# A change to a kernel

A Trainium2 kernel in Tile. Each change is traced through the code before it is run; then its result is given, and at the end why.

## The inputs

From the reference program:

~~~python
D_MODEL = 1024
BATCH = 1
SEQ = 2048
DEPTH = 2
N_MEM = 256
HEAD_DIM = 64
EPS = 1e-6
A_HEADS = 8
A_WIDTH = A_HEADS * HEAD_DIM
CHUNK = 128
POOL_WINDOWS = (2, 4, 8, 16)
B_GROUPS = len(POOL_WINDOWS)
B_GROUP_DIM = 128
B_WIDTH = B_GROUPS * B_GROUP_DIM
C_Q_HEADS = 8
C_KV_HEADS = 2
C_GROUP = C_Q_HEADS // C_KV_HEADS
C_Q_WIDTH = C_Q_HEADS * HEAD_DIM
C_KV_WIDTH = C_KV_HEADS * HEAD_DIM
WINDOW = 128
BLOCK = 128
D_WIDTH = 512
CONV_WIDTH = 31
M_HEADS = 4
M_WIDTH = M_HEADS * HEAD_DIM
OUT_WIDTH = A_WIDTH + B_WIDTH + M_WIDTH
EVEN_SIZES = (A_WIDTH, A_WIDTH, A_WIDTH, B_WIDTH, B_WIDTH, M_WIDTH, M_WIDTH)
ODD_SIZES = (C_Q_WIDTH, C_KV_WIDTH, C_KV_WIDTH, C_Q_WIDTH, D_WIDTH, D_WIDTH, D_WIDTH, M_WIDTH, M_WIDTH)
EVEN_IN = sum(EVEN_SIZES)
ODD_IN = sum(ODD_SIZES)
N_EVEN = (DEPTH + 1) // 2
N_ODD = DEPTH // 2
kernel_name = "hybrid_gmlp_pool_swa_conv_memory_trunk"
_first_inputs = setup_inputs
_narrow_inputs = setup_inputs
~~~

The reference program's inputs, by name, type and shape:

~~~text
x: float32 [1, 2048, 1024]
mem: float32 [1, 256, 1024]
norm_g: float32 [2, 1024]
mem_norm_g: float32 [1024]
w_mem_kv: float32 [2, 1024, 512]
m_qnorm: float32 [2, 64]
m_knorm: float32 [2, 64]
w_in_even: float32 [1, 1024, 3072]
w_out_even: float32 [1, 1280, 1024]
a_ln_g: float32 [1, 512]
a_ln_b: float32 [1, 512]
a_ws: float32 [1, 8, 128, 128]
a_bs: float32 [1, 8, 128]
b_w: float32 [1, 4, 128, 128]
b_scale: float32 [1, 512]
w_in_odd: float32 [1, 1024, 3328]
w_out_odd: float32 [1, 1280, 1024]
c_qnorm: float32 [1, 64]
c_knorm: float32 [1, 64]
c_sink: float32 [1, 8]
d_dw: float32 [1, 31, 512]
d_dw_b: float32 [1, 512]
d_ln_g: float32 [1, 512]
d_ln_b: float32 [1, 512]
d_pw: float32 [1, 512, 512]
~~~

## The kernel

This version passes the check below. Parts that the changes do not touch are left out, as marked.

~~~python
from contextlib import ExitStack, contextmanager
import numpy as np
import concourse.bass as bass
import concourse.tile as tile
from concourse import mybir
from concourse.masks import make_identity
from concourse._compat import with_exitstack
F32 = mybir.dt.float32
F32R = mybir.dt.float32r
AF = mybir.ActivationFunctionType
ALU = mybir.AluOpType
AX = mybir.AxisListType
ET = mybir.EngineType
PSUM = bass.MemoryType.PSUM
P = 128
S = 2048
D = 1024
TB = 512
NB = S // TB
NT = TB // P
KC = D // P
EPS = 1e-6
NEG = -1e30
AHEAD = 400
TAPS = 31
HALO = TAPS - 1
WINDOWS = (2, 4, 8, 16)
_KEPT = (("ng0", 8), ("ng1", 8), ("alng", 4), ("dwb", 4), ("dlg", 4), ("dlb", 4), ("sink", 8),
         ("upp", P), ("turned", P), ("invc", 64), ("bones", 2))
_ONCE = (("mg", 8), ("alnb", 4), ("bsc", 4), ("dw", 4 * TAPS), ("mq0", 64), ("mk0", 64), ("mq1", 64), ("mk1", 64),
         ("cq", 64), ("ck", 64))
_COLS = {}
def _layout(which, parts):
    off = 0
    for name, n in parts:
        _COLS[name] = (which, off, off + n)
        off += n
    return off
_NKEPT = _layout(0, _KEPT)
_NONCE = _layout(1, _ONCE)
@with_exitstack
def trunk(ctx: ExitStack, tc: tile.TileContext, x, mem, par, par1, wkv, w_v, w_cm0, w_kvc, w_cm1, w_o0, w_o1, awt, bw, dpw, abse, out):
    nc = tc.nc
    V, A, G, T = nc.vector, nc.scalar, nc.gpsimd, nc.tensor
    big = ctx.enter_context(tc.tile_pool(name="big", bufs=1))
    mov = ctx.enter_context(tc.tile_pool(name="mov", bufs=1))
    wp = ctx.enter_context(tc.tile_pool(name="wp", bufs=3))
    pp_ = ctx.enter_context(tc.tile_pool(name="pp", bufs=1))
    const = ctx.enter_context(tc.tile_pool(name="const", bufs=1))
    rp = ctx.enter_context(tc.tile_pool(name="rp", bufs=2))
    sb = ctx.enter_context(tc.tile_pool(name="sb", bufs=1))
    sm = ctx.enter_context(tc.tile_pool(name="sm", bufs=2))
    ps = ctx.enter_context(tc.tile_pool(name="ps", bufs=1, space=PSUM))
    def bank(tag, bufs):
        return ps.tile([P, TB], F32, tag=tag, name=tag, bufs=bufs)
    spare = [0, False]
    def mm_bank():
        spare[0] += 1
        return bank("cv", 1) if spare[1] and spare[0] % 3 == 0 else bank("mm", 2)
    def tr_bank():
        return bank("tr", 4)
    def sc_bank():
        return bank("tr", 4)
    def pv_bank():
        return bank("pv", 1)
    def short(dt=F32):
        return pp_.tile([P, TB + 14], dt, tag="u2", name="u2", bufs=4)
    def half(tag, bufs, dt=F32):
        pool = mov if tag in ("yh", "yl", "q") else sb
        return pool.tile([P, TB], dt, tag=tag, name=tag, bufs=bufs)
    def small(tag, n):
        return sm.tile([P, n], F32, tag=f"s{n}", name=tag, bufs={1: 6, 2: 6, 4: 8, 6: 2, 8: 10, 16: 4, 32: 2}[n])
    pc = const.tile([P, _NKEPT], F32, name="pc")
    once = sb.tile([P, D], F32, tag="row", name="once", bufs=4)
    def par_of(name):
        t, a, b = _COLS[name]
        return (pc, once)[t][:, a:b]
    ident = const.tile([P, P], F32, name="ident")
    make_identity(nc, ident)
    nhalf = const.tile([P, 8], F32, name="nhalf")
    V.memset(nhalf, -0.5)
    ones = const.tile([P, P], F32, name="ones")
    V.memset(ones, 1.0)
    xtail = const.tile([P, 4, HALO], F32, name="xtail")
    V.memset(xtail, 0.0)
    @contextmanager
    def behind(*engines):
        with ExitStack() as st:
            for e in engines:
                traced = reversed(nc.cur_bb.bb.instructions)
                st.enter_context(tc.issue_after(next(i for i in traced if i.engine == e)))
            yield
    def after_last(e):
        return tc.issue_after(next(i for i in reversed(nc.cur_bb.bb.instructions) if i.engine == e))
    def hi_of(hi, raw):
        return A.copy(hi, raw)
    def lo_of(eng, lo, raw, hi):
        eng.tensor_tensor(lo, raw, hi.bitcast(F32), op=ALU.subtract)
    def mm3(out, lh, ll, rh, rl, first, last):
        T.matmul(out, lhsT=lh, rhs=rh, start=first, stop=False)
        T.matmul(out, lhsT=lh, rhs=rl, start=False, stop=False)
        T.matmul(out, lhsT=ll, rhs=rh, start=False, stop=last)
    def together(first, *made):
        for m in made:
            tc.add_manual_dep(first.ins, m.ins.name, mybir.DependencyInfo(
                mybir.DependencyClass.Sync, mybir.DependencyReason.DATA), reason="together")
    turns, share = [0], [3]
    halves, hold = {}, []
    def wslot(src, n=1024, eng=None, key=None, raw=None):
        w = wp.tile([P, 2, 1024], F32R, tag="w", name="w", bufs=4)[:, :, :n]
        hi, lo = w[:, 0], w[:, 1]
        if key in halves:
            nc.sync.dma_start(w.bitcast(F32), halves[key])
            return hi, lo
        if raw is None:
            raw = rp.tile([P, 1024], F32, tag="wr", name="wr", bufs=2)[:, :n]
        nc.sync.dma_start(raw, src)
        hi_of(hi, raw)
        turns[0] += 1
        with hold.pop() if hold else ExitStack():
            lo_of(eng or (V if turns[0] % share[0] == 0 else G), lo, raw, hi)
        if key:
            halves[key] = tc.dram_tile([P, 2, n], F32, name="w_" + "_".join(map(str, key)))
            nc.sync.dma_start(halves[key], w.bitcast(F32))
        return hi, lo
    def view(pair, pat, **kw):
        return [t.rearrange(pat, **kw) for t in pair]
    def rsq(tag, src, n, mul):
        t = small(tag + "a", n)
        if mul is None:
            V.tensor_scalar(t, src, EPS, None, op0=ALU.add)
        else:
            V.tensor_scalar(t, src, mul, EPS, op0=ALU.mult, op1=ALU.add)
        r = small(tag + "b", n)
        G.tensor_tensor(r, t, nhalf[:, :n], op=ALU.pow)
        return r
    def square_sum(srcs, n_buf=1):
        bufs = []
        for _ in range((n_buf + 2) // 2):
            t = p_tile().rearrange("p a b -> p (a b)")
            bufs += [t[:, :TB], t[:, TB:]]
        total, bufs = bufs[0], bufs[1:]
        for i, src in enumerate(srcs):
            sq = bufs[i % n_buf] if i else total
            A.activation(sq, src, AF.Square)
            if i:
                (V if n_buf > 1 else G).tensor_tensor(total, total, sq, op=ALU.add)
        return total, bufs[0]
    def token_scale(sums, width):
        total, free = sums
        n = width // P
        pb = tr_bank()
        for t in range(n):
            for c in range(0, TB, width):
                T.matmul(pb[:, 2 * t:2 * t + 2], lhsT=total[:, c + t * P:c + (t + 1) * P], rhs=ones[:, :2],
                         start=(c == 0), stop=(c + width == TB))
        r = rsq("nrs", pb[:, 0:2 * n:2], n, 1.0 / D)
        diag = free[:, :width]
        V.tensor_tensor(diag.rearrange("p (t c) -> p t c", c=P), ident.unsqueeze(1).to_broadcast([P, n, P]),
                        r.unsqueeze(2).to_broadcast([P, n, P]), op=ALU.mult)
        return diag, r
    def spread(diag, width):
        pb = tr_bank()[:, :width]
        T.matmul(pb, lhsT=ones, rhs=diag, start=True, stop=True)
        return pb
    def scaled(src, gain, r):
        V.scalar_tensor_tensor(src, src, gain, r, op0=ALU.mult, op1=ALU.mult)
    def xn_tile():
        return [big.tile([P, KC, TB], F32R, tag=t, name=t, bufs=1) for t in ("xnh", "xnl")]
    sgu_d = tc.dram_tile([P, 12 * P], F32, name="sgu_d")
    def sgu_tile():
        t = sb.tile([P, 15 * P], F32, tag="kt", name="sgu", bufs=1)[:, :12 * P]
        w3 = t.rearrange("p (h t) -> p h t", t=P)
        return t, w3[:, :8], w3[:, 8:]
    bsc = const.tile([P, 4], F32, name="bsc")
    dwh = const.tile([P, 4, TAPS], F32, name="dwh")
    nsink = const.tile([P, 8], F32, name="nsink")
    gk = const.tile([P, 64], F32, name="gk")
    htail = const.tile([P, 4, HALO], F32, name="htail")
    ktail = const.tile([P, 4, P], F32R, name="ktail")
    vtail = const.tile([P, P], F32, name="vtail")
    mkv = [tc.dram_tile([2, P, TB], F32, name=f"mkv{l}") for l in range(2)]
    def prep_even():
        nc.sync.dma_start(once[:, :_NONCE], par1)
        t, wt, abias = sgu_tile()
        nc.sync.dma_start(wt, awt)
        nc.sync.dma_start(abias, abse)
        for h in range(8):
            G.affine_select(out=wt[:, h, :], in_=wt[:, h, :], pattern=[[1, P]], base=0,
                            channel_multiplier=-1, compare_op=ALU.is_ge, fill=0.0)
        pb = tr_bank()
        for h in range(8):
            T.matmul(pb[64 * (h % 2):64 * (h % 2) + 64, (h // 2) * P:(h // 2 + 1) * P],
                     lhsT=ones[:, :64], rhs=wt[:, h, :], start=True, stop=True)
        for i in range(4):
            V.scalar_tensor_tensor(
                abias[:, i, :], pb[:, i * P:(i + 1) * P], par_of("alnb")[:, i:i + 1],
                abias[:, i, :], op0=ALU.mult, op1=ALU.add)
        V.tensor_scalar(bsc, par_of("bsc"), 0.5, None, op0=ALU.mult)
        nc.sync.dma_start(sgu_d, t)
        return wt, abias
    def prep_odd():
        V.tensor_scalar(dwh.rearrange("p a b -> p (a b)"), par_of("dw"), 0.5, None, op0=ALU.mult)
        V.tensor_scalar(nsink, par_of("sink"), -1.0, None, op0=ALU.mult)
        V.tensor_tensor(gk, par_of("cq"), par_of("ck"), op=ALU.mult)
        V.memset(htail, 0.0)
        V.tensor_copy(ktail, htail.rearrange("p a b -> p (a b)")[:, :1].unsqueeze(2).to_broadcast([P, 4, P]))
        V.memset(vtail, 0.0)
    def mem_start():
        hx = sb.tile([P, 4, HALO + TB], F32, tag="hx", name="hx", bufs=1).rearrange("p a b -> p (a b)")
        nc.sync.dma_start(hx[:, :2 * D], mem)
        return hx, square_sum([hx[:, c * TB:(c + 1) * TB] for c in range(4)])
    def mem_norm(hx, diag):
        memt = [[pp_.tile([P, 4, 256], F32R, tag="p", name="p", bufs=4) for _ in range(2)] for _ in range(2)]
        m3 = hx[:, :2 * D].rearrange("p (k m) -> p k m", k=KC)
        r = spread(diag, 256)
        for k in range(KC):
            scaled(m3[:, k, :], par_of("mg")[:, k:k + 1], r)
        for j in range(2):
            src = m3[:, 4 * j:4 * j + 4, :]
            hi_of(memt[0][j], src)
            lo_of(V, memt[1][j], src, memt[0][j])
        return memt
    def prep_mem(memt):
        for l in range(2):
            gm = sb.tile([P, P], F32, tag="kn", name="kn", bufs=2)[:, :64]
            V.tensor_tensor(gm, par_of(f"mq{l}"), par_of(f"mk{l}"), op=ALU.mult)
            kv = sb.tile([P, 2, 2, 256], F32, tag="pt", name="kv", bufs=2)
            pbs = [mm_bank() for _ in range(2)]
            for j in range(4):
                wh, wl = view(wslot(wkv[l, j]), "p (k n) -> p k n", k=2)
                for k in (2 * j, 2 * j + 1):
                    for mt in range(2):
                        ms = slice(mt * P, (mt + 1) * P)
                        mm3(pbs[mt], memt[0][k // 4][:, k % 4, ms], memt[1][k // 4][:, k % 4, ms],
                            wh[:, k % 2, :], wl[:, k % 2, :], k == 0, k == KC - 1)
            for mt in range(2):
                A.copy(kv[:, 1, mt, :], pbs[mt][:, 256:])
                mem_keys(gm, mt, pbs[mt][:, :256], kv[:, 0])
            nc.sync.dma_start(mkv[l].rearrange("a p m -> p a m"), kv.rearrange("p a b m -> p a (b m)"))
    def mem_keys(gm, mt, pb, dst):
        sq = short()
        A.activation(sq[:, :256], pb, AF.Square)
# ... lines 244 to 250 left out
        V.tensor_tensor(kv3, kv3, gm.unsqueeze(1).to_broadcast([P, 4, 64]), op=ALU.mult)
        tb = tr_bank()
        for c in range(2):
            T.transpose(tb[:, c * P:(c + 1) * P], kn[:, c * P:(c + 1) * P], ident)
        A.copy(dst.rearrange("p c (t m) -> p c t m", t=2)[:, :, mt, :], tb[:, :256].rearrange("p (c m) -> p c m", c=2))
    lowr, high = slice(0, 64), slice(64, 128)
    def stack_keys(dst, src):
        for g, rows in enumerate((lowr, high)):
            for to in (lowr, high):
                A.copy(dst[to, g], src[rows])
            for to in (lowr, high):
                lo_of(V, dst[to, 2 + g], src[rows], dst[rows, g])
    def stack_queries(pb):
        qq = [half("q", 8, F32R) for _ in range(2)]
        for g, (rows, other) in enumerate(((lowr, high), (high, lowr))):
            A.copy(qq[g][rows], pb[rows])
            lo_of(V, qq[g][other], pb[rows], qq[g][rows])
        return qq
    def score(out, q, g, cols, keys):
        T.matmul(out, lhsT=q[g][:, cols], rhs=keys[:, g], start=True, stop=False)
        T.matmul(out, lhsT=q[g][:, cols], rhs=keys[:, 2 + g], start=False, stop=True)
    bg = []
    def pump(n):
        for _ in range(n):
            if bg:
                bg.pop(0)()
    def proj(xn, w_cm, unit, after=None):
        wh, wl = view(wslot(w_cm[unit], key=("cm", int(w_cm is w_cm1), unit)), "p (k c) -> p k c", k=KC)
        pb = mm_bank()
        for k in range(KC):
            with tc.issue_after(after.ins) if after and k == 0 else ExitStack():
                mm3(pb, wh[:, k, :], wl[:, k, :], xn[0][:, k, :], xn[1][:, k, :], k == 0, k == KC - 1)
        pump(2)
        return pb
    def finish(y):
        hi = half("yh", 4, F32R)
        lo = half("yl", 4, F32R)
        done[0] = hi_of(hi, y)
        lo_of(G, lo, y, hi)
        return hi, lo
    def gate(st, w_cm, unit, after=None):
        pb = proj(st["xn"], w_cm, unit, after)
        th = short()
        A.activation(th[:, :TB], pb, AF.Tanh, scale=0.5)
        y = half("gt", 8)
        V.scalar_tensor_tensor(y, th[:, :TB], 1.0, pb, op0=ALU.add, op1=ALU.mult)
        return y
    def query_steps(st, w_cm, units, heads, tag):
        qs = []
        n_u = len(units)
        r = small(tag, NT * heads).rearrange("p (t h) -> p t h", t=NT)
        def step(n, u):
            pb = proj(st["xn"], w_cm, u)
            qs.append(stack_queries(pb))
            sq = short()
            A.activation(sq[:, :TB], pb, AF.Square)
            sp = pv_bank()[:, :2 * NT]
            for tt in range(NT):
                T.matmul(sp[:, 2 * tt:2 * tt + 2], lhsT=sq[:, tt * P:(tt + 1) * P], rhs=par_of("bones"),
                         start=True, stop=True)
            t = small("qss", 2 * NT)
            V.tensor_scalar(t, sp, 64 * EPS, None, op0=ALU.add)
            G.tensor_tensor(r[:, :, n:n + n_u + 1:n_u], t.rearrange("p (t g) -> p t g", t=NT),
                            nhalf[:, :2 * NT].rearrange("p (t g) -> p t g", t=NT), op=ALU.pow)
        return (qs, r), [lambda n=n, u=u: step(n, u) for n, u in enumerate(units)]
    def queries(st, w_cm, units, heads, tag):
        q, steps = query_steps(st, w_cm, units, heads, tag)
        for f in steps:
            f()
        return q
    def p_tile():
        return pp_.tile([P, 4, 256], F32, tag="p", name="p", bufs=4)
    def weigh(p, rd):
        for h in range(4):
            G.tensor_scalar(p[:, h, :], p[:, h, :], rd[:, h:h + 1], 1.0, op0=ALU.mult, op1=ALU.mult)
    def turn(p):
        pt = sb.tile([P, 2, 4, P], F32, tag="pt", name="pt", bufs=2)
        made = []
        for m in range(2):
            tb = tr_bank()
            for h in range(4):
                T.transpose(tb[:, h * P:(h + 1) * P], p[:, h, m * P:(m + 1) * P], ident)
            dst = pt[:, m].rearrange("p h t -> p (h t)")
            made.append(A.copy(dst, tb) if m == 0 else V.tensor_copy(dst, tb))
        return pt, made
    def mem_scores(km, qs, qr, tt):
        p = p_tile()
        mx = small("mmx", 4)
        banks = [sc_bank() for _ in range(2)]
        for n in range(2):
            for hh in range(2):
                score(banks[hh][:, n * 256:(n + 1) * 256], qs[n], hh, slice(tt * P, (tt + 1) * P), km[:, :, n, :])
        for hh in range(2):
            V.tensor_reduce(mx[:, 2 * hh:2 * hh + 2], banks[hh].rearrange("p (n m) -> p n m", n=2), axis=AX.X, op=ALU.max)
        nb = small("mnb", 4)
        V.scalar_tensor_tensor(nb, mx, -1.0, qr[:, tt, :], op0=ALU.mult, op1=ALU.mult)
        den = small("mde", 4)
        for h in range(4):
            A.activation(p[:, h, :], banks[h // 2][:, (h % 2) * 256:(h % 2) * 256 + 256], AF.Exp,
                         bias=nb[:, h:h + 1], scale=qr[:, tt, h:h + 1], accum_out=den[:, h:h + 1])
        rd = small("mrd", 4)
        V.reciprocal(rd, den)
        weigh(p, rd)
        return p
    def mem_values(ys, vm, p, tt):
        pt, made = turn(p)
        pv = pv_bank()
        with tc.high_priority(offset=AHEAD):
            for n in range(2):
                for i, mt in enumerate((1, 0)):
                    for g in range(2):
                        mm = T.matmul(
                                 pv[64 * g:64 * g + 64, n * P:(n + 1) * P],
                                 lhsT=vm[:, mt, (2 * n + g) * 64:(2 * n + g + 1) * 64], rhs=pt[:, mt, 2 * g + n, :],
                                 start=(i == 0), stop=(i == 1), skip_group_check=True)
                        if n + i + g == 0:
                            together(mm, *made)
        for n in range(2):
            yv = ys[n][:, tt * P:(tt + 1) * P]
            V.scalar_tensor_tensor(yv, pv[:, n * P:(n + 1) * P], 0.5, yv, op0=ALU.mult, op1=ALU.mult)
    def load_mem(l):
        km = sb.tile([P, 4, 2, 256], F32R, tag="km", name="km", bufs=1)
        vm = sb.tile([P, 2, 256], F32, tag="vm", name="vm", bufs=1)
        t = short()[:, :TB]
        nc.sync.dma_start(t, mkv[l][0])
        nc.sync.dma_start(vm.rearrange("p a b -> p (a b)"), mkv[l][1])
        stack_keys(km, t.rearrange("p (c m) -> p c m", c=2))
        return km, vm
    def memory(l, q, ys, fill):
        qs, qr = q
        km, vm = load_mem(l)
        ps_ = [None] * NT
        for tt in range(NT + 1):
            if tt < NT:
                ps_[tt] = mem_scores(km, qs, qr, tt)
            if tt > 0:
                mem_values(ys, vm, ps_[tt - 1], tt - 1)
            if tt < NT:
                fill(tt)
        return [finish(y) for y in ys]
    paced, rate, done = [], [1], [None]
    class Norm:
        def __init__(self, src, gains, in_odd, n_buf=1, between=None):
            self.gains, self.xs = gains, []
            parts = [sb.tile([P, D], F32, tag="pt", name="x", bufs=2) for _ in range(2)]
            if in_odd:
                hx = sb.tile([P, 4, HALO + TB], F32, tag="hx", name="hx", bufs=1).rearrange("p a b -> p (a b)")
                parts += [hx[:, :D], hx[:, D:2 * D]]
            else:
                parts += [p_tile().rearrange("p a b -> p (a b)") for _ in range(2)]
            for j, r in enumerate(parts):
                nc.sync.dma_start(r, src[j])
                self.xs += [r[:, :TB], r[:, TB:]]
                if between:
# ... lines 405 to 407 left out
        def split_raw(self):
            hi = [half(t, 4, F32R) for t in ("yh", "yl") for _ in range(4)]
            lo = [half("q", 8, F32R) for _ in range(KC)]
            bufs = [p_tile().rearrange("p a b -> p (a b)") for _ in range(2)]
            bufs = [b[:, c:c + TB] for b in bufs for c in (0, TB)]
            for k in range(KC):
                g = self.gains[:, k:k + 1]
                A.activation(hi[k], self.xs[k], AF.Identity, scale=g)
                V.scalar_tensor_tensor(lo[k], self.xs[k], g, hi[k].bitcast(F32), op0=ALU.mult, op1=ALU.subtract)
                sq = bufs[1 + k % 3] if k else bufs[0]
                A.activation(sq, self.xs[k], AF.Square)
                if k:
                    V.tensor_tensor(bufs[0], bufs[0], sq, op=ALU.add)
            self.total = bufs[0], bufs[1]
            return hi, lo
        def measure(self):
            self.diag, self.r = token_scale(self.total, TB)
        def scale(self):
            r = spread(self.diag, TB)
            paced.extend(lambda k=k: scaled(self.xs[k], self.gains[:, k:k + 1], r) for k in range(KC))
        def bring(self):
            self.rb = spread(self.diag, TB)
        def scale_split(self):
            xn = xn_tile()
            r = self.rb
            for k in range(KC):
                t = short()[:, :TB]
                V.scalar_tensor_tensor(t, self.xs[k], self.gains[:, k:k + 1], r, op0=ALU.mult, op1=ALU.mult)
                hi_of(xn[0][:, k, :], t)
                lo_of((G, V)[k % 2], xn[1][:, k, :], t, xn[0][:, k, :])
            return xn
        def split(self):
            flush()
            xn = xn_tile()
            def one(k):
                hi_of(xn[0][:, k, :], self.xs[k])
                lo_of(G, xn[1][:, k, :], self.xs[k], xn[0][:, k, :])
            rate[0] = 3
            paced.extend(lambda k=k: one(k) for k in range(KC))
            return xn
    def pace(after):
        with tc.issue_after(after.ins), tc.issue_after(done[0].ins):
            for f in paced[:rate[0]]:
                f()
        del paced[:rate[0]]
    def flush():
        for f in paced:
            f()
        paced.clear()
    def out_steps(st, first, ys):
        rows = st["rows"]
        w_o = w_o1 if st["odd"] else w_o0
# ... lines 460 to 462 left out
        def step(u):
            q, c = divmod(u, per)
            if q not in ws:
                ws[q] = view(wslot(w_o[first + q], key=("o", int(st["odd"]), first + q)), "p (u k n) -> p u k n", u=per, k=n)
            wh, wl = ws[q]
            pb = mm_bank()
            for k in range(n):
                mm3(pb, wh[:, c, k, :], wl[:, c, k, :], ys[k][0], ys[k][1], k == 0, k == n - 1)
            pump(2)
            row = rows[u // 2][:, (u % 2) * TB:(u % 2 + 1) * TB]
            add = V.tensor_tensor(row, pb, row, op=ALU.add)
            pace(add)
        return [lambda u=u: step(u) for u in range(KC)]
    def project_out(st, first, ys):
        for f in out_steps(st, first, ys):
            f()
    def start_rows(st, src):
        st["rows"] = [sb.tile([P, D], F32, tag="row", name="row", bufs=4) for _ in range(4)]
        for j in range(4):
            nc.sync.dma_start(st["rows"][j], src[j])
    def store_rows(st, dst):
        for j in range(4):
            if st["last"] and j == 3:
                for cs in (slice(0, TB), slice(TB, D)):
                    nc.sync.dma_start(dst[j][:, cs], st["rows"][j][:, cs])
            else:
                nc.sync.dma_start(dst[j], st["rows"][j])
    def pool_windows(st, df_, g):
        hx, b, w = st["hx"], st["b"], WINDOWS[g]
        pb = proj(st["xn"], w_cm0, 8 + g)
# ... lines 493 to 512 left out
    def pool_map(st, g, df, wb):
        y = gate(st, w_cm0, 12 + g)
        hi = short(F32R)[:, :TB]
        lo = short(F32R)[:, :TB]
        hi_of(hi, df)
        lo_of(V, lo, df, hi)
        pv = tr_bank()
        mm3(pv, wb[0][:, g, :], wb[1][:, g, :], hi, lo, True, True)
        V.scalar_tensor_tensor(y, pv, bsc[:, g:g + 1], y, op0=ALU.mult, op1=ALU.mult)
        return finish(y)
    def sgu(st, i, xhs, wt, abias):
        y = gate(st, w_cm0, 4 + i)
        pv = pv_bank()
# ... lines 526 to 532 left out
        V.scalar_tensor_tensor(
            t1.rearrange("p (c t) -> p c t", c=NT), pv.rearrange("p (c t) -> p c t", c=NT),
            par_of("alng")[:, i:i + 1], abias[:, i, :].unsqueeze(1).to_broadcast([P, NT, P]),
            op0=ALU.mult, op1=ALU.add)
        V.tensor_tensor(y, t1, y, op=ALU.mult)
        pb = proj(st["xn"], w_cm0, i)
        last = V.scalar_tensor_tensor(y, pb, 0.5, y, op0=ALU.mult, op1=ALU.mult)
        y = finish(y)
        pace(last)
        return y
    def even(st, ahead):
        b, xn = st["b"], st["xn"]
        if b:
            t, wt, abias = sgu_tile()
            nc.sync.dma_start(t, sgu_d)
        xhs = [half("xc", 4) for _ in range(NT)]
        src = [[t[:, k, :] for k in range(KC)] for t in xn] if xn else lead_raw
        pbs = [bank(*t) for t in (("mm", 2), ("mm", 2), ("tr", 4), ("tr", 4))] if b == 0 else [tr_bank() for _ in range(NT)]
        for j in range(4):
            if b:
                with behind(ET.DVE):
                    w = wslot(w_v[j], key=("v", j))
            else:
                w = first_v[j]
                if j == 3:
                    lead.measure()
                    hold.extend(after_last(ET.Pool) for _ in range(2))
            wh, wl = view(w, "p (k n) -> p k n", k=2)
            for k in (2 * j, 2 * j + 1):
                if b == 0 and k == 7:
                    lead.bring()
                for tt in range(NT):
                    ts = slice(tt * P, (tt + 1) * P)
                    with behind(ET.PE) if b == 0 and k >= 6 and tt == 0 else ExitStack():
                        mm3(pbs[tt], src[0][k][:, ts], src[1][k][:, ts], wh[:, k % 2, :], wl[:, k % 2, :],
                            k == 0, k == KC - 1)
        r = None
        if not xn:
            r = lead.r
            xn = st["xn"] = lead.scale_split()
        for tt in range(NT):
            if r is not None:
                A.activation(xhs[tt], pbs[tt], AF.Identity, scale=r[:, tt:tt + 1])
            else:
                A.copy(xhs[tt], pbs[tt])
            standard(xhs[tt], xhs[tt])
        if b == 0:
            with behind(ET.PE, ET.SP, ET.Pool, ET.DVE, ET.Activation):
                wt, abias = prep_even()
                prep_odd()
            with behind(ET.PE, ET.Pool, ET.DVE, ET.Activation):
                mx, total = mem_start()
            diag, _ = token_scale(total, 256)
        q = queries(st, w_cm0, (16, 17), 4, "qm")
        if b == 0:
            memt = mem_norm(mx, diag)
        gm = [gate(st, w_cm0, 18 + n) for n in range(2)]
        if b == 0:
            prep_mem(memt)
        start_rows(st, x[b])
        hx = st["hx"] = sb.tile([P, 4, HALO + TB], F32, tag="hx", name="hx", bufs=1)
        V.tensor_copy(hx[:, :, :HALO], xtail)
        df = [None] * 4
        ym = memory(0, q, gm, lambda tt: pool_windows(st, df, tt))
        nx = ahead()
        wb = view(wslot(bw, TB, key=("bw",)), "p (g d) -> p g d", g=4)
        yb = [pool_map(st, g, df[g], wb) for g in range(3)]
        project_out(st, 8, ym)
        yb.append(pool_map(st, 3, df[3], wb))
        ya = [sgu(st, 0, xhs, wt, abias)]
        steps = out_steps(st, 4, yb)
        for f in steps[:4]:
            f()
        with behind(ET.PE):
            nx.measure()
        for f in steps[4:]:
# ... lines 609 to 617 left out
    def standard(pb, xh):
        bs = small("bst", 6)
        V.bn_stats(bs, pb)
        ag = small("bag", 2)
        V.bn_aggr(ag, bs)
        r = rsq("ars", ag[:, 1:2], 1, None)
        V.tensor_scalar(xh, pb, ag[:, 0:1], r, op0=ALU.subtract, op1=ALU.mult)
        return xh
    def glu_gate(st, u):
        pb = proj(st["xn"], w_cm1, 12 + u)
        th = st["th"] = short()
        A.activation(th[:, :TB], pb, AF.Tanh, scale=0.5)
    def glu(st, u):
        hx, th = st["hx"], st["th"]
        pa = proj(st["xn"], w_cm1, 8 + u)
        V.scalar_tensor_tensor(hx[:, u, HALO:], th[:, :TB], 1.0, pa, op0=ALU.add, op1=ALU.mult)
        V.tensor_copy(htail[:, u, :], hx[:, u, TB:])
        cv = half("xc", 4)
        st["conv"].append(cv)
        acc = bank("cv", 1)
        def tap(k):
            dst = cv if k == TAPS - 1 else acc
            src = hx[:, u, k:k + TB]
            w = dwh[:, u, k:k + 1]
            if k == 0:
                V.tensor_scalar(dst, src, w, par_of("dwb")[:, u:u + 1], op0=ALU.mult, op1=ALU.add)
            else:
                V.scalar_tensor_tensor(dst, src, w, acc, op0=ALU.mult, op1=ALU.add)
        bg.extend(lambda k=k: tap(k) for k in range(TAPS))
    def keys(st):
        xn, kt, va = st["xn"], st["kt"], st["va"]
        ws = [view(wslot(w_kvc[q], key=("kvc", q)), "p (k n) -> p k n", k=4) for q in range(2)]
        for tt in range(NT):
            pb = mm_bank()
            ts = slice(tt * P, (tt + 1) * P)
            for k in range(KC):
                wh, wl = ws[k // 4]
                mm3(pb[:, :256], xn[0][:, k, ts], xn[1][:, k, ts], wh[:, k % 4, :], wl[:, k % 4, :],
                    k == 0, k == KC - 1)
            pump(2)
            ss = small("kss", 2)
            sq = short()
            for h in range(2):
                A.activation(sq[:, h * 64:h * 64 + 64], pb[:, h * 64:h * 64 + 64], AF.Square, accum_out=ss[:, h:h + 1])
            A.copy(va[:, 1 + tt, :], pb[:, P:2 * P])
            r = rsq("krs", ss, 2, 1.0 / 64)
            kn = sb.tile([P, P], F32, tag="kn", name="kn", bufs=2)
            for h in range(2):
                V.scalar_tensor_tensor(kn[:, h * 64:h * 64 + 64], pb[:, h * 64:h * 64 + 64], r[:, h:h + 1], gk,
                                       op0=ALU.mult, op1=ALU.mult)
            tb = tr_bank()
            T.transpose(tb[:, :P], kn, ident)
            stack_keys(kt[:, :, P + tt * P:P + (tt + 1) * P], tb[:, :P])
        V.tensor_copy(ktail, kt[:, :, TB:].bitcast(F32))
        V.tensor_copy(vtail, va[:, NT, :])
    def odd(st, ahead):
        b, xn = st["b"], st["xn"]
        start_rows(st, h1[b])
        hx = sb.tile([P, 4, HALO + TB], F32, tag="hx", name="hx", bufs=1)
        V.tensor_copy(hx[:, :, :HALO], htail)
        kt = sb.tile([P, 4, P + TB], F32R, tag="kt", name="kt", bufs=1)
        va = sb.tile([P, NT + 1, P], F32, tag="va", name="va", bufs=1)
        V.tensor_copy(kt[:, :, :P], ktail.bitcast(F32))
        V.tensor_copy(va[:, 0, :], vtail)
        st.update(hx=hx, kt=kt, va=va, conv=[])
# ... lines 683 to 687 left out
        gm = []
        fills += fq + [lambda n=n: gm.append(gate(st, w_cm1, 22 + n)) for n in range(2)]
        def run(k):
            for _ in range(k):
                if fills:
                    fills.pop(0)()
        km, vm = load_mem(1)
        cq, gc, gd, yc, steps = [], [], [], [], []
        pc, pm = {}, {}
        def do_query():
            cq.append(queries(st, w_cm1, (0, 1, 2, 3), 8, "qc"))
        def do_gates(k):
            for _ in range(k):
                gc.append(gate(st, w_cm1, 4 + len(gc)))
        def end_c():
            yc.extend(finish(y) for y in gc)
            steps.extend(out_steps(st, 0, yc))
        for ev in _SEQ.split():
            k = int(ev[1:] or 0)
            if ev[0] == "f":
                run(k)
            elif ev[0] == "q":
                do_query()
            elif ev[0] == "g":
                do_gates(k or 4)
            elif ev[0] == "S":
                pc[k] = swa_scores(st, cq[0], k)
            elif ev[0] == "V":
                last = swa_values(st, gc, pc.pop(k), k)
            elif ev[0] == "d":
                gd += [gate(st, w_cm1, 16 + u, last) for u in range(k)]
            elif ev[0] == "e":
                end_c()
            elif ev[0] == "s":
                pm[k] = mem_scores(km, qm[0], qm[1], k)
            elif ev[0] == "v":
                mem_values(gm, vm, pm.pop(k), k)
            elif ev[0] == "o":
                for _ in range(k):
                    if steps:
                        steps.pop(0)()
        run(len(fills))
        for f in steps:
            f()
        ym = [finish(y) for y in gm]
        gd.append(gate(st, w_cm1, 18))
        pump(len(bg))
        nx = ahead()
        xhs = conv_norm(st)
        gd.append(gate(st, w_cm1, 19))
        if nx:
            nx.measure()
        hd = conv_swish(st, xhs)
        project_out(st, 8, ym)
        if nx:
            nx.scale()
        rate[0] = 2
        yd = conv_mix(st, hd, gd)
        if nx:
            st["next"] = nx.split()
        project_out(st, 4, yd)
        flush()
        store_rows(st, out[b])
    def swa_scores(st, q, tt):
        qs, qr = q
        kt = st["kt"]
        start = st["b"] == 0 and tt == 0
        pp = p_tile().rearrange("p a (b c) -> p (a b) c", c=P)
        mx = small("cmx", 8)
        upp = par_of("upp").bitcast(mybir.dt.int32).unsqueeze(1).to_broadcast([P, 2, P])
        if start:
            never = short()[:, :2 * P].rearrange("p (i c) -> p i c", i=2)
            V.memset(never, NEG)
        for n2 in range(2):
            banks = [sc_bank() for _ in range(2)]
            for i in range(2):
                n = 2 * n2 + i
                for g in range(2):
                    score(banks[g][:, i * 256:(i + 1) * 256], qs[n], g, slice(tt * P, (tt + 1) * P),
                          kt[:, :, tt * P:tt * P + 256])
            for g in range(2):
                h = 4 * g + 2 * n2
                both = banks[g].rearrange("p (i w c) -> p i w c", i=2, w=2)
                own = pp[:, h:h + 2, :]
                A.copy(own, both[:, :, 1, :])
                V.copy_predicated(own, upp, never if start else both[:, :, 0, :])
                V.tensor_reduce(mx[:, h:h + 2], own, axis=AX.X, op=ALU.max)
        nb = small("cnb", 8)
        V.scalar_tensor_tensor(nb, mx, -1.0, qr[:, tt, :], op0=ALU.mult, op1=ALU.mult)
        V.tensor_tensor(nb, nb, nsink, op=ALU.min)
        es = small("ces", 8)
        V.tensor_tensor(es, par_of("sink"), nb, op=ALU.add)
        A.activation(es, es, AF.Exp)
        den = small("cde", 8)
        for h in range(8):
            A.activation(pp[:, h, :], pp[:, h, :], AF.Exp, bias=nb[:, h:h + 1], scale=qr[:, tt, h:h + 1],
                         accum_out=den[:, h:h + 1])
        V.tensor_tensor(den, den, es, op=ALU.add)
        rd = small("crd", 8)
        V.reciprocal(rd, den)
        for g in range(2):
            hs = slice(4 * g, 4 * g + 4)
            G.tensor_tensor(pp[:, hs, :], pp[:, hs, :], rd[:, hs].unsqueeze(2).to_broadcast([P, 4, P]), op=ALU.mult)
        return pp
    def swa_values(st, ys, pp, tt):
        pts, made = [], []
        for g in range(2):
            tb = tr_bank()
            for n in range(4):
                T.transpose(tb[:, n * P:(n + 1) * P], pp[:, 4 * g + n, :], ident)
            pt = sb.tile([P, 2, 4, P], F32, tag="pt", name="pt", bufs=2)
            tb3 = tb.rearrange("p (n t) -> p n t", n=4)
            A.copy(pt[:, 0], tb3)
            made.append(V.tensor_tensor(pt[:, 1], tb3, par_of("turned").unsqueeze(1).to_broadcast([P, 4, P]),
                                        op=ALU.mult))
            made.append(G.affine_select(out=pt[:, 0], in_=pt[:, 0], pattern=[[0, 4], [-1, P]], base=-1,
                                        channel_multiplier=1, compare_op=ALU.is_ge, fill=0.0))
            pts.append(pt)
        pv = pv_bank()
        with tc.high_priority(offset=AHEAD):
            for m in range(2):
                for g in (1, 0):
                    mm = T.matmul(
                             pv[64 * g:64 * g + 64, :], lhsT=st["va"][:, tt + m, 64 * g:64 * g + 64],
                             rhs=pts[g][:, m].rearrange("p h t -> p (h t)"), start=(m == 0), stop=(m == 1),
                             skip_group_check=True)
                    if m == 0 and g == 1:
                        together(mm, *made)
        for n in range(4):
            yv = ys[n][:, tt * P:(tt + 1) * P]
            V.scalar_tensor_tensor(yv, pv[:, n * P:(n + 1) * P], 0.5, yv, op0=ALU.mult, op1=ALU.mult)
        return mm
    def conv_norm(st):
        pump(len(bg))
        cv = st["conv"]
        xhs = []
        for tt in range(NT):
            if tt % 2 == 0:
                pair = p_tile().rearrange("p h m -> p (h m)")
            tb = tr_bank()
            for u in range(4):
                T.transpose(tb[:, u * P:(u + 1) * P], cv[u][:, tt * P:(tt + 1) * P], ident)
            xhs.append(standard(tb, pair[:, (tt % 2) * TB:(tt % 2 + 1) * TB]))
        return xhs
    def conv_swish(st, xhs):
        cv = st["conv"]
        hd = []
        for u in range(4):
            tb = tr_bank()
            for tt in range(NT):
                T.transpose(tb[:, tt * P:(tt + 1) * P], xhs[tt][:, u * P:(u + 1) * P], ident)
            yy = short()
            A.activation(yy[:, :TB], tb, AF.Identity, scale=par_of("dlg")[:, u:u + 1], bias=par_of("dlb")[:, u:u + 1])
            th = short()
            A.activation(th[:, :TB], yy[:, :TB], AF.Tanh, scale=0.5)
            h = cv[u]
            V.scalar_tensor_tensor(h, th[:, :TB], 1.0, yy[:, :TB], op0=ALU.add, op1=ALU.mult)
            if u % 2 == 0:
                pair = [pp_.tile([P, 4, 256], F32R, tag="p", name="p", bufs=4).rearrange("p h m -> p (h m)")
                        for _ in range(2)] if u == 0 else pair
            hi = half("q", 8, F32R)
            lo = pair[u // 2][:, (u % 2) * TB:(u % 2 + 1) * TB]
            hi_of(hi, h)
            lo_of(V, lo, h, hi)
            hd.append((hi, lo))
        return hd
    def conv_mix(st, hd, ys):
        ws = [view(wslot(dpw[q], key=("dpw", q)), "p (k n) -> p k n", k=2) for q in range(2)]
        for u in range(4):
            pb = mm_bank()
            for k in range(4):
                us = slice(u * P, (u + 1) * P)
                wh, wl = ws[k // 2]
                mm3(pb, wh[:, k % 2, us], wl[:, k % 2, us], hd[k][0], hd[k][1], k == 0, k == 3)
            pace(V.scalar_tensor_tensor(ys[u], pb, 0.25, ys[u], op0=ALU.mult, op1=ALU.mult))
        return [finish(y) for y in ys]
    h1 = [tc.dram_tile([4, P, D], F32, name=f"h1_{b}") for b in range(NB)]
    order = [(0, 0), (0, 1), (1, 0), (0, 2), (1, 1), (0, 3), (1, 2), (1, 3)][:_STAGES]
    nc.sync.dma_start(pc, par)
    first_v = []
    lead = Norm(x[0], par_of("ng0"), False,
                between=lambda j: first_v.append(
                    wslot(w_v[j], eng=G, key=("v", j), raw=sb.tile([P, D], F32, tag="row", name="wr", bufs=4))))
    lead_raw = lead.split_raw()
    xn = None
    for n, (is_odd, b) in enumerate(order):
        def ahead():
            if n + 1 < len(order):
                o2, b2 = order[n + 1]
                return Norm(h1[b2] if o2 else x[b2], par_of("ng1" if o2 else "ng0"), is_odd)
        st = dict(odd=is_odd, b=b, xn=xn, last=n + 1 == len(order))
        share[0] = _SHARE[is_odd]
        spare[1] = not is_odd
        (odd if is_odd else even)(st, ahead)
        xn = st.get("next")
_STAGES = 8
_OUT = (NB, 4, P, D)
_SHARE = (3, 1000)
_SEQ = ("f6 q S0 g2 S1 g2 V0 f1 S2 V1 f1 S3 V2 f4 s0 V3 e d2 "
        "s1 o2 v0 s2 v1 o2 s3 v2 o2 v3")
_TC = dict(schedule_with_timeline_sim=True)
_INS = ["x", "mem", "par", "par1", "wkv", "w_v", "w_cm0", "w_kvc", "w_cm1", "w_o0", "w_o1", "awt", "bw", "dpw", "abse"]
def _cm_units(w, cols):
    u = w.reshape(KC, P, w.shape[1])[:, :, cols]
    u = u.reshape(KC, P, len(cols) // P, P)
    return np.ascontiguousarray(u.transpose(2, 1, 0, 3)).reshape(len(cols) // P, P, KC * P)
def _tm_slots(w, per):
    k, n = w.shape
    v = w.reshape(k // P // per, per, P, n).transpose(0, 2, 1, 3)
    return np.ascontiguousarray(v).reshape(k // P // per, P, per * n)
def _out_slots(w, n):
    per = KC // n
    v = w.reshape(n, P, n, per, P).transpose(2, 1, 3, 0, 4)
    return np.ascontiguousarray(v).reshape(n, P, D)
def _chan(v):
    return v.reshape(-1, P).T
def _rep(v):
    return np.broadcast_to(v.reshape(1, -1), (P, v.size))
# ... lines 906 to 925 left out
    def put(name, v):
        t, s, e = _COLS[name]
        (par, par1)[t][:, s:e] = v
# ... lines 929 to 952 left out
def kernel(**inputs):
# ... lines 954 to 958 left out
    for name in _INS:
        a = laid[name]
        arrays[f"in_{name}_dram"] = a
        args.append(nc.dram_tensor(f"in_{name}_dram", a.shape, mybir.dt.from_np(a.dtype), kind="ExternalInput").ap())
    o = nc.dram_tensor("out_0_dram", _OUT, F32, kind="ExternalOutput").ap()
# ... lines 964 to 969 left out
~~~

## The check

Each version is built for the chip and then run in the instruction-level simulator with its race detector on. The run must end, and the outputs must be finite and agree with the reference within bounds. A version can fail by a data race, a semaphore race, a deadlock, NaN or inf, wrong values, a read of memory that it has not written, or a refusal by the build. The simulator fills memory that was never written with NaN and refuses most reads of bytes that still belong to an earlier tile. Tile gives a tile its slot at its first write; tiles of one tag take their slots in the order in which the code first writes them, while other ready work may be reordered; a deadlock over slots is found when the kernel is built. The race detector takes semaphore waits and drains, with what follows from them, as order. Queue order serves between TensorE's matmuls and transposes, except in the row-tile case below; on another engine it does not order a compute instruction's write after an earlier compute instruction's read, whatever the distance. It also counts as data races, when nothing orders them, two engines on one PSUM bank and 32-partition quadrant, reads included; two matmuls from different row tiles of one tiling mode into one bank and quadrant; and two Pool instructions in which different Q7 cores both read or both write the same 16 partitions, the cores being counted from each operand's start partition. A wait on an engine's compute instruction covers its earlier compute instructions. Most reads of SBUF or PSUM bytes last written under another tensor's name are refused, padding included.

## Change 1, to the kernel above

~~~diff
--- before.py
+++ after.py
@@ -24,6 +24,7 @@
 AHEAD = 400
 TAPS = 31
 HALO = TAPS - 1
+GT = 9
 WINDOWS = (2, 4, 8, 16)
 _KEPT = (("ng0", 8), ("ng1", 8), ("alng", 4), ("dwb", 4), ("dlg", 4), ("dlb", 4), ("sink", 8),
          ("upp", P), ("turned", P), ("invc", 64), ("bones", 2))
@@ -209,11 +210,18 @@
     def mem_start():
         hx = sb.tile([P, 4, HALO + TB], F32, tag="hx", name="hx", bufs=1).rearrange("p a b -> p (a b)")
         nc.sync.dma_start(hx[:, :2 * D], mem)
-        return hx, square_sum([hx[:, c * TB:(c + 1) * TB] for c in range(4)])
-    def mem_norm(hx, diag):
+        sq = [half("gt", GT) for _ in range(4)]
+        for c in range(4):
+            A.activation(sq[c], hx[:, c * TB:(c + 1) * TB], AF.Square)
+            if c:
+                V.tensor_tensor(sq[0], sq[0], sq[c], op=ALU.add)
+        return hx, (sq[0], sq[1])
+    def mem_spread(diag):
+        pb = tr_bank()[:, :256]
+        return T.matmul(pb, lhsT=ones, rhs=diag, start=True, stop=True), pb
+    def mem_norm(hx, r):
         memt = [[pp_.tile([P, 4, 256], F32R, tag="p", name="p", bufs=4) for _ in range(2)] for _ in range(2)]
         m3 = hx[:, :2 * D].rearrange("p (k m) -> p k m", k=KC)
-        r = spread(diag, 256)
         for k in range(KC):
             scaled(m3[:, k, :], par_of("mg")[:, k:k + 1], r)
         for j in range(2):
@@ -269,8 +277,11 @@
     def score(out, q, g, cols, keys):
         T.matmul(out, lhsT=q[g][:, cols], rhs=keys[:, g], start=True, stop=False)
         T.matmul(out, lhsT=q[g][:, cols], rhs=keys[:, 2 + g], start=False, stop=True)
-    bg = []
+    bg, bg_g = [], []
     def pump(n):
+        for _ in range(1 if n < TAPS else n):
+            if bg_g:
+                bg_g.pop(0)()
         for _ in range(n):
             if bg:
                 bg.pop(0)()
@@ -292,7 +303,7 @@
         pb = proj(st["xn"], w_cm, unit, after)
         th = short()
         A.activation(th[:, :TB], pb, AF.Tanh, scale=0.5)
-        y = half("gt", 8)
+        y = half("gt", GT)
         V.scalar_tensor_tensor(y, th[:, :TB], 1.0, pb, op0=ALU.add, op1=ALU.mult)
         return y
     def query_steps(st, w_cm, units, heads, tag):
@@ -430,10 +441,11 @@
         def scale_split(self):
             xn = xn_tile()
             r = self.rb
+            self.his = []
             for k in range(KC):
                 t = short()[:, :TB]
                 V.scalar_tensor_tensor(t, self.xs[k], self.gains[:, k:k + 1], r, op0=ALU.mult, op1=ALU.mult)
-                hi_of(xn[0][:, k, :], t)
+                self.his.append(hi_of(xn[0][:, k, :], t))
                 lo_of((G, V)[k % 2], xn[1][:, k, :], t, xn[0][:, k, :])
             return xn
         def split(self):
@@ -547,7 +559,7 @@
             nc.sync.dma_start(t, sgu_d)
         xhs = [half("xc", 4) for _ in range(NT)]
         src = [[t[:, k, :] for k in range(KC)] for t in xn] if xn else lead_raw
-        pbs = [bank(*t) for t in (("mm", 2), ("mm", 2), ("tr", 4), ("tr", 4))] if b == 0 else [tr_bank() for _ in range(NT)]
+        pbs = [bank(*t) for t in (("tr", 4), ("tr", 4), ("tr", 4), ("cv", 1))] if b == 0 else [tr_bank() for _ in range(NT)]
         for j in range(4):
             if b:
                 with behind(ET.DVE):
@@ -572,7 +584,8 @@
             xn = st["xn"] = lead.scale_split()
         for tt in range(NT):
             if r is not None:
-                A.activation(xhs[tt], pbs[tt], AF.Identity, scale=r[:, tt:tt + 1])
+                with tc.issue_after(lead.his[2 * tt + 1].ins):
+                    A.activation(xhs[tt], pbs[tt], AF.Identity, scale=r[:, tt:tt + 1])
             else:
                 A.copy(xhs[tt], pbs[tt])
             standard(xhs[tt], xhs[tt])
@@ -580,13 +593,14 @@
             with behind(ET.PE, ET.SP, ET.Pool, ET.DVE, ET.Activation):
                 wt, abias = prep_even()
                 prep_odd()
-            with behind(ET.PE, ET.Pool, ET.DVE, ET.Activation):
-                mx, total = mem_start()
+            mx, total = mem_first
             diag, _ = token_scale(total, 256)
         q = queries(st, w_cm0, (16, 17), 4, "qm")
+        gm = [gate(st, w_cm0, 18)]
         if b == 0:
-            memt = mem_norm(mx, diag)
-        gm = [gate(st, w_cm0, 18 + n) for n in range(2)]
+            r, memr = mem_spread(diag)
+            memt = mem_norm(mx, memr)
+        gm.append(gate(st, w_cm0, 19, r if b == 0 else None))
         if b == 0:
             prep_mem(memt)
         start_rows(st, x[b])
@@ -634,16 +648,18 @@
         V.tensor_copy(htail[:, u, :], hx[:, u, TB:])
         cv = half("xc", 4)
         st["conv"].append(cv)
-        acc = bank("cv", 1)
+        on_g = u == 0
+        acc = cv if on_g else bank("cv", 1)
+        eng = G if on_g else V
         def tap(k):
             dst = cv if k == TAPS - 1 else acc
             src = hx[:, u, k:k + TB]
             w = dwh[:, u, k:k + 1]
             if k == 0:
-                V.tensor_scalar(dst, src, w, par_of("dwb")[:, u:u + 1], op0=ALU.mult, op1=ALU.add)
+                eng.tensor_scalar(dst, src, w, par_of("dwb")[:, u:u + 1], op0=ALU.mult, op1=ALU.add)
             else:
-                V.scalar_tensor_tensor(dst, src, w, acc, op0=ALU.mult, op1=ALU.add)
-        bg.extend(lambda k=k: tap(k) for k in range(TAPS))
+                eng.scalar_tensor_tensor(dst, src, w, acc, op0=ALU.mult, op1=ALU.add)
+        (bg_g if on_g else bg).extend(lambda k=k: tap(k) for k in range(TAPS))
     def keys(st):
         xn, kt, va = st["xn"], st["kt"], st["va"]
         ws = [view(wslot(w_kvc[q], key=("kvc", q)), "p (k n) -> p k n", k=4) for q in range(2)]
@@ -715,7 +731,7 @@
             elif ev[0] == "V":
                 last = swa_values(st, gc, pc.pop(k), k)
             elif ev[0] == "d":
-                gd += [gate(st, w_cm1, 16 + u, last) for u in range(k)]
+                gd += [gate(st, w_cm1, 16 + len(gd), last) for _ in range(k)]
             elif ev[0] == "e":
                 end_c()
             elif ev[0] == "s":
@@ -730,15 +746,14 @@
         for f in steps:
             f()
         ym = [finish(y) for y in gm]
-        gd.append(gate(st, w_cm1, 18))
-        pump(len(bg))
+        pump(TAPS * 4)
         nx = ahead()
         xhs = conv_norm(st)
-        gd.append(gate(st, w_cm1, 19))
         if nx:
             nx.measure()
-        hd = conv_swish(st, xhs)
         project_out(st, 8, ym)
+        hd, turned = conv_swish(st, xhs)
+        gd.append(gate(st, w_cm1, 19, turned))
         if nx:
             nx.scale()
         rate[0] = 2
@@ -818,7 +833,7 @@
             V.scalar_tensor_tensor(yv, pv[:, n * P:(n + 1) * P], 0.5, yv, op0=ALU.mult, op1=ALU.mult)
         return mm
     def conv_norm(st):
-        pump(len(bg))
+        pump(TAPS * 4)
         cv = st["conv"]
         xhs = []
         for tt in range(NT):
@@ -835,7 +850,9 @@
         for u in range(4):
             tb = tr_bank()
             for tt in range(NT):
-                T.transpose(tb[:, tt * P:(tt + 1) * P], xhs[tt][:, u * P:(u + 1) * P], ident)
+                t = T.transpose(tb[:, tt * P:(tt + 1) * P], xhs[tt][:, u * P:(u + 1) * P], ident)
+            if u == 1:
+                turned = t
             yy = short()
             A.activation(yy[:, :TB], tb, AF.Identity, scale=par_of("dlg")[:, u:u + 1], bias=par_of("dlb")[:, u:u + 1])
             th = short()
@@ -850,7 +867,7 @@
             hi_of(hi, h)
             lo_of(V, lo, h, hi)
             hd.append((hi, lo))
-        return hd
+        return hd, turned
     def conv_mix(st, hd, ys):
         ws = [view(wslot(dpw[q], key=("dpw", q)), "p (k n) -> p k n", k=2) for q in range(2)]
         for u in range(4):
@@ -869,6 +886,7 @@
                 between=lambda j: first_v.append(
                     wslot(w_v[j], eng=G, key=("v", j), raw=sb.tile([P, D], F32, tag="row", name="wr", bufs=4))))
     lead_raw = lead.split_raw()
+    mem_first = mem_start()
     xn = None
     for n, (is_odd, b) in enumerate(order):
         def ahead():
@@ -883,7 +901,7 @@
 _STAGES = 8
 _OUT = (NB, 4, P, D)
 _SHARE = (3, 1000)
-_SEQ = ("f6 q S0 g2 S1 g2 V0 f1 S2 V1 f1 S3 V2 f4 s0 V3 e d2 "
+_SEQ = ("f6 q S0 g2 S1 g2 V0 f1 S2 V1 f1 S3 V2 f4 s0 d1 V3 e d2 "
         "s1 o2 v0 s2 v1 o2 s3 v2 o2 v3")
 _TC = dict(schedule_with_timeline_sim=True)
 _INS = ["x", "mem", "par", "par1", "wkv", "w_v", "w_cm0", "w_kvc", "w_cm1", "w_o0", "w_o1", "awt", "bw", "dpw", "abse"]
~~~

### Trace

1. The hunks, in order.
- `GT = 9`: tag "gt" goes from 8 to 9 slots of [128, 512] fp32.
- `mem_start`: squares go into four "gt" tiles instead of tag "p". `mem_spread` returns the matmul and a "tr" bank. `mem_norm` takes `r`.
- `bg_g` is a second deferred list, and `pump` pops from it first.
- `gate` uses `GT`.
- `scale_split` records the `hi_of` copies in `self.his`.
- `pbs` for b == 0: three "tr" banks and one "cv" bank.
- The `xhs[tt]` activation is issued after `lead.his[2 * tt + 1]`.
- `even`: `mem_first` is used. The spread sits between gates 18 and 19, and gate 19 is issued after it.
- `glu`: for u == 0 the taps run on GpSimd with `acc = cv` in SBUF.
- Event "d" indexes by `len(gd)`.
- End of `odd`: gate 18 removed, `pump(TAPS * 4)`, `project_out(st, 8, ym)` before `conv_swish`, gate 19 after `turned`.
- `conv_norm` pumps `TAPS * 4`. `conv_swish` also returns `turned`.
- `mem_first = mem_start()` after `split_raw`.
- `_SEQ` gains "d1".

2. `mem_start` and tag "gt". The DMA writes `hx[:, :2 * D]`, 2048 of 4 × 542 = 2168 columns, and the squares read c × 512 up to 2048. `sq[0..3]` are each written whole by `A.activation` before the adds read them. `token_scale` reads `sq[0]` as `total` and writes `free[:, :256]`, which is `sq[1]`, after its read in the add. `sq[1]` stays live until `mem_spread`. At that point the tag holds at most `sq[0..3]` and gate 18, 5 of 9. The single "hx" slot is released by `mem_norm`'s last `lo_of`, which precedes the `st["hx"]` allocation in `even`.

3. PSUM "tr" in the first even block. Does `pbs` starve the norm? `pbs[0..2]` hold three of four slots from k = 0 until the `xhs` activations. `lead.measure()` at j = 3 takes the fourth in `token_scale` and frees it once `rsq` reads `pb[:, 0:2 * n:2]`. `lead.bring()` at k = 7 then takes it as `self.rb`, held through `scale_split`. The activations that free `pbs` follow `his[1]`, `his[3]`, `his[5]`, `his[7]`, which depend on `rb` and `short()` and not on `pbs`, so no cycle forms. `pbs[3]` is the first "cv" tile; `mm_bank` asks for "cv" only later, in `proj`. Banks remain 2 + 4 + 1 + 1 = 8.

4. `mem_spread`. `diag` is written by `V.tensor_tensor` in `token_scale` before the matmul reads it. `r` is rebound to the matmul, and `proj` uses `after.ins` at k == 0. For b > 0 the argument is `None`. The earlier `r = lead.r` is finished with by then. `memr` is read by `scaled` as the one PSUM input.

5. Gate indices in `odd`. "d1": `len(gd)` = 0, unit 16. "d2": the comprehension is evaluated whole before `gd +=` extends the list, so `len(gd)` is 1 on both trips. Both gates project unit 17, giving `gd` = units [16, 17, 17], then 19 is appended. The passing code builds [16, 17], appends 18, appends 19. `conv_mix` multiplies `ys[2]` into the mix for channels 256..383, so that chunk is gated by unit 17's columns where unit 18's belong. The count stays 4, the values stay finite and are wrong in every odd block. The repeated key ("cm", 1, 17) is served from `halves`, written on the first call. `last` is defined at "d1", where it is the one set by "V2".

6. "gt" count at its peak. `gm` 2 (from the fills, exhausted by "f4" or earlier; the first fills are left out), `gc` 4, "d1" 1: 7. "e" finishes `gc` into "yh"/"yl", and "d2" brings at most 9 of 9. After `finish` of `gm`, only `gd` remains. Tags "yh"/"yl" hold `ym` until `project_out(st, 8, ym)`, which still precedes `conv_mix`. The extra slot costs 2048 bytes a partition; the total cannot be formed because `pool_windows`, `sgu` and others are partly left out.

7. Moving `conv_swish` after `project_out`. Tag "p": the `parts` of `Norm` with `in_odd` true take "pt" and "hx", not "p". `conv_norm` holds 2 tiles; `nx.measure()` uses the norm's sum tiles, whose allocation is in the left-out lines of `__init__`; `conv_swish` takes 2 more, in the same allocation order as before. `turned` is set at u = 1, tt = 3, and gate 19 waits on it in TensorE order only.

8. The GpSimd taps, data flow. Tap 0 writes all of `cv` from `hx[:, 0, 0:512]`; taps 1..30 read and write `cv` in place; tap 30 reads `hx[:, 0, 30:542]`, the row's end. All operands start at partition 0 over 128 partitions, so each Q7 core stays on its own 16. No operand is in PSUM, which the Trainium skill's GPSIMD Engine Reference forbids. `pump(2)` pops one GpSimd tap per call; `pump(124)` has n ≥ 31 and drains both lists before `ahead()` and `conv_norm`.

9. The GpSimd taps, instruction. With u = 0, k = 0 issues `G.tensor_scalar` with two pointer scalars, mult then add; `weigh` issues the two-op form on GpSimd with one pointer. With k = 1 the line is `eng.scalar_tensor_tensor(dst, src, w, acc, ...)` with `eng = G`. Every other printed use of `scalar_tensor_tensor` in the kernel is `V.`, among them those in `scaled`, `gate`, `mem_scores`, `swa_values`, `conv_mix`. On GpSimd the kernel uses `tensor_tensor`, `tensor_scalar` and `affine_select`; `lo_of` picks between engines only for `tensor_tensor`. The Trainium skill's "VectorE: DVE Perf Modes" names `scalar_tensor_tensor` among the Vector instructions the back end checks, and the GpSimd page lists no fused three-operand form among that engine's operations. The Trainium skill does not say outright that Pool refuses it. The evidence points to an instruction and engine pairing that the build for the chip rejects, 30 times per odd block, first at tap 1 of block (1, 0).

10. Weighing. Two faults stand. The duplicated unit 17 of step 5 is certain on every schedule and yields finite wrong values, but it shows only at the final comparison. The `G.scalar_tensor_tensor` of step 9 is met when the kernel is built, ahead of any simulation; it is likely rather than proven from the printed lines. A space refusal from the ninth "gt" slot would be met at the same stage. The forecast is a refusal by the build, with wrong values as the outcome if GpSimd accepts the instruction. A pass is excluded by step 5.

Verdict before the run: the build refuses it (chance of passing: 2 in 100).

### Result

The version was refused by the build.

~~~text
ValueError: I-4114: Engine Pool is invalid for TensorScalarPtr instruction. Must be DVE. A scalar_tensor_tensor runs only on the Vector engine (DVE), and the compiler refuses the program. Use nc.vector.scalar_tensor_tensor
  line 294, in proj: pump(2)
  line 284, in pump: bg_g.pop(0)()
  line 662, in <lambda>: (bg_g if on_g else bg).extend(lambda k=k: tap(k) for k in range(TAPS))
  line 661, in tap: eng.scalar_tensor_tensor(dst, src, w, acc, op0=ALU.mult, op1=ALU.add)
~~~

## Trying a fix

Step 9 found it: the message's Pool `TensorScalarPtr` is tap 1 of `glu(st, 0)`, reached through `pump(2)` in `proj`. On GpSimd the products and sums of taps 1 to 30 need separate instructions. Step 5's duplicated unit 17, a second fault, is mended too: `gd` must grow between its gates.

~~~diff
--- before.py
+++ after.py
@@ -658,6 +658,10 @@
             if k == 0:
                 eng.tensor_scalar(dst, src, w, par_of("dwb")[:, u:u + 1], op0=ALU.mult, op1=ALU.add)
+            elif on_g:
+                prod = short()[:, :TB]
+                G.tensor_scalar(prod, src, w, 1.0, op0=ALU.mult, op1=ALU.mult)
+                G.tensor_tensor(dst, acc, prod, op=ALU.add)
             else:
-                eng.scalar_tensor_tensor(dst, src, w, acc, op0=ALU.mult, op1=ALU.add)
+                V.scalar_tensor_tensor(dst, src, w, acc, op0=ALU.mult, op1=ALU.add)
         (bg_g if on_g else bg).extend(lambda k=k: tap(k) for k in range(TAPS))
     def keys(st):
@@ -732,5 +736,6 @@
                 last = swa_values(st, gc, pc.pop(k), k)
             elif ev[0] == "d":
-                gd += [gate(st, w_cm1, 16 + len(gd), last) for _ in range(k)]
+                for _ in range(k):
+                    gd.append(gate(st, w_cm1, 16 + len(gd), last))
             elif ev[0] == "e":
                 end_c()
~~~

GpSimd already runs both replacement forms in `weigh` and `lo_of`. Each product takes one of the four existing "u2" slots and frees it at its add, so no space is added and no slot cycle appears. The gates become units 16, 17, 18, 19, with at most 9 "gt" tiles. The remaining risks are the ninth slot's 2048 bytes, whose total rests on left-out lines, and a fault in the reordered banks or tag "p" that the early refusal hid. Chance of passing: 77 in 100.

The patched version passed the check.

The run confirms the split taps on GpSimd, the "u2" slots they share and the space for nine "gt" tiles; the patched version was not run on a chip. The patch cures the fault and keeps unit 0's taps off the Vector engine. It gives up the fused form: taps 1 to 30 now take two Pool instructions each. The unit 17 mend passed only together with it, so no run tests either hunk alone.

## Why change 1 failed

The deciding rule comes from the message: the fused `scalar_tensor_tensor` is an instruction of the Vector engine alone, so the build refuses it on GpSimd whatever its operands. Before the change, both branches of `tap` named `V` outright, which kept every tap on an engine that has the instruction.

`tensor_scalar` and `tensor_tensor` carry no such limit in this kernel, so a multiply and an add issued apart may run there.

On a chip. The build refuses this version, so no program exists and nothing reaches a chip.

The trace in hindsight. Step 9 decided it, by an inference from indirect evidence that the message confirms; its count of 30 such taps per odd block (k = 1..30) holds. Tap 0's `tensor_scalar` with two pointer scalars was traced on GpSimd without refusal, and the patched version passes with it. Step 5's list [16, 17, 17, 19] recounts correctly, but its wrong values were never run. The space doubt of steps 6 and 10 about `GT = 9` is settled: the patched version keeps the nine slots and passes. Steps 6 and 7 rested partly on left-out lines of `odd` and `__init__`.

To carry over. When a change turns a fixed engine into a variable such as `eng = G if on_g else V`, check every instruction issued through that variable, in each branch, against the new engine.
